# A change to a kernel

A Trainium2 kernel in Tile for eight cores. Each change is traced through the code before it is run; then its result is given, and at the end why.

## The inputs

From the reference program:

~~~python
D_MODEL = 1024
BATCH = 1
SEQ = 512
DEPTH = 2
CHUNK = 64
EPS = 1e-6
NEG_INF = -1e30
ATTN_HEADS = 8
ATTN_KV_HEADS = 2
ATTN_GROUP = ATTN_HEADS // ATTN_KV_HEADS
ATTN_HEAD_DIM = 64
ATTN_WIDTH = ATTN_HEADS * ATTN_HEAD_DIM
ATTN_KV_WIDTH = ATTN_KV_HEADS * ATTN_HEAD_DIM
WINDOW = 128
WINDOW_CHUNKS = WINDOW // CHUNK
BAND = WINDOW_CHUNKS * CHUNK
NUM_BUCKETS = 32
MAX_DISTANCE = 128
POOL_WIDTH = D_MODEL // 2
POOL_WINDOWS = (2, 4, 8, 16)
POOL_GROUPS = len(POOL_WINDOWS)
POOL_GROUP_DIM = POOL_WIDTH // POOL_GROUPS
SSM_WIDTH = D_MODEL
SSM_HEAD_DIM = 64
SSM_HEADS = SSM_WIDTH // SSM_HEAD_DIM
SSM_GROUPS = 4
SSM_HEADS_PER_GROUP = SSM_HEADS // SSM_GROUPS
SSM_STATE = 128
SSM_CONV = 4
SSM_CHUNK = CHUNK
SSM_CONV_DIM = SSM_WIDTH + 2 * SSM_GROUPS * SSM_STATE
N_BRANCHES = 3
IN_WIDTH = sum(IN_SPLITS)
kernel_name = "hybrid_gated_streaming_block"
_drawn_inputs = setup_float32
def setup_float32(seed: int = 0) -> dict:
    key = jax.random.key(0)
    ks = jax.random.split(key, 24)
    f32 = jnp.float32
    def nrm(k, shape, sc):
        return jax.random.normal(k, shape, f32) * sc
    dt0 = jnp.exp(jax.random.uniform(ks[12], (DEPTH, SSM_HEADS), f32, float(np.log(1e-3)), float(np.log(1e-1))))
    return {
        'x': nrm(ks[0], (BATCH, SEQ, D_MODEL), 1.0),
        'c': nrm(ks[1], (BATCH, D_MODEL), 1.0),
        'w_ada': nrm(ks[2], (DEPTH, D_MODEL, 3 * D_MODEL), 0.5 * D_MODEL ** -0.5),
        'b_ada': nrm(ks[3], (DEPTH, 3 * D_MODEL), 0.02),
        'norm_w': 1.0 + nrm(ks[4], (DEPTH, D_MODEL), 0.02),
        'w_in': nrm(ks[5], (DEPTH, D_MODEL, IN_WIDTH), D_MODEL ** -0.5),
        'rel_bias': nrm(ks[6], (NUM_BUCKETS, ATTN_HEADS), 0.5),
        'attn_sinks': nrm(ks[7], (DEPTH, ATTN_HEADS), 1.0),
        'pool_w': nrm(ks[8], (DEPTH, POOL_GROUPS, POOL_GROUP_DIM, POOL_GROUP_DIM), POOL_GROUP_DIM ** -0.5),
        'pool_scale': 1.0 + nrm(ks[9], (DEPTH, POOL_WIDTH), 0.1),
        'conv_w': nrm(ks[10], (DEPTH, SSM_CONV, SSM_CONV_DIM), SSM_CONV ** -0.5),
        'conv_b': nrm(ks[11], (DEPTH, SSM_CONV_DIM), 0.02),
        'dt_bias': dt0 + jnp.log(-jnp.expm1(-dt0)),
        'a_log': jnp.log(jax.random.uniform(ks[13], (DEPTH, SSM_HEADS), f32, 1.0, 16.0)),
        'd_skip': 1.0 + nrm(ks[14], (DEPTH, SSM_HEADS), 0.1),
        'ssm_norm_w': 1.0 + nrm(ks[15], (DEPTH, SSM_WIDTH), 0.02),
        'w_pa': nrm(ks[16], (DEPTH, ATTN_WIDTH, D_MODEL), ATTN_WIDTH ** -0.5),
        'w_pb': nrm(ks[17], (DEPTH, POOL_WIDTH, D_MODEL), POOL_WIDTH ** -0.5),
        'w_pc': nrm(ks[18], (DEPTH, SSM_WIDTH, D_MODEL), SSM_WIDTH ** -0.5),
        'w_out': nrm(ks[19], (DEPTH, D_MODEL, D_MODEL), D_MODEL ** -0.5),
        'final_norm_w': 1.0 + nrm(ks[20], (D_MODEL,), 0.02),
    }
def setup_float32(seed=0):
    import zlib
    import numpy as np
    out = dict(_drawn_inputs(seed))
    spreads = {}
    factors = {'norm_w': 6.944,
     'rel_bias': 4.758,
     'attn_sinks': 8.0,
     'pool_scale': 4.02,
     'conv_b': 64.0,
     'd_skip': 200.0,
     'ssm_norm_w': 192.149,
     'final_norm_w': 27.304,
     'a_log': 2.864}
    for name, (base, spread) in spreads.items():
        noise = np.random.default_rng([zlib.crc32(name.encode()), seed]).standard_normal(out[name].shape)
        drawn = base * np.exp(spread * noise) if base else spread * noise
        out[name] = __import__('jax').numpy.asarray(drawn.astype(out[name].dtype))
    for name, factor in factors.items():
        out[name] = (out[name] * factor).astype(out[name].dtype)
    return out
def setup_inputs():
    return {k: jnp.asarray(v).astype(jnp.bfloat16) for k, v in setup_float32(0).items()}
~~~

## The kernel

This version passes the check below. Parts that the changes do not touch are left out, as marked.

~~~python
import numpy as np
import ml_dtypes
from concourse import bass, mybir
AF = mybir.ActivationFunctionType
OP = mybir.AluOpType
AX = mybir.AxisListType
BF = mybir.dt.bfloat16
F32 = mybir.dt.float32
EIGHT = ("core_a", "core_b", "hbm")
ALL = [list(range(8))]
EPS = 1e-6
def input_shard_spec():
    return {
# ... lines 14 to 16 left out
        "rel_bias": (None, EIGHT),
        "attn_sinks": (None, EIGHT),
        "dt_bias": (None, EIGHT),
        "a_log": (None, EIGHT),
        "d_skip": (None, EIGHT),
    }
def _consts():
    i = np.arange(128)
    ident = np.eye(128)
    tri = (i[:, None] <= i[None, :]).astype(np.float64)
    upper = (i[:, None] > i[None, :]).astype(np.float64)
    neg = np.where(i[:, None] > i[None, :], -1e30, 0.0)
    ones = np.ones((128, 128))
    return np.concatenate([ident, tri, upper, neg, ones], axis=1).astype(ml_dtypes.bfloat16)
def _pool_tables():
# ... lines 32 to 34 left out
    for g, w in enumerate((2, 4, 8, 16)):
# ... lines 36 to 48 left out
    b = ret + np.where(n < max_exact, n, large)
    return (np.arange(32)[:, None] == b[None, :]).astype(ml_dtypes.bfloat16)
def kernel(tc, ins, outs):
    nc = tc.nc
    from contextlib import ExitStack
    ET = mybir.EngineType
    with ExitStack() as st:
        sb = st.enter_context(tc.sbuf_pool(name="sb", bufs=1))
        wk = st.enter_context(tc.sbuf_pool(name="wk", bufs=1))
        pp = st.enter_context(tc.psum_pool(name="pp", bufs=1))
        st.enter_context(tc.manual_schedule(engines={ET.PE, ET.Activation, ET.DVE, ET.Pool, ET.SP}))
        _body(tc, nc, ins, outs, sb, wk, pp)
# ... lines 61 to 66 stand in the diff
    def bc3(ap, n, t=64):
        return ap.unsqueeze(2).to_broadcast([ap.shape[0], n, t])
    c_d = nc.inline_tensor(_consts(), name="k_consts")
    pool_d = nc.inline_tensor(_pool_tables(), name="k_pool")
    oh_d = nc.inline_tensor(_bucket_onehot(), name="k_onehot")
    f_d = nc.dram_tensor("k_fscratch", [64, 256], BF)
    ccol = sb.tile([128, 8], BF, name="ccol")
    bcol = sb.tile([128, 2, 3], BF, name="bcol")
    x_rows = sb.tile([64, 1024], BF, name="x_rows")
# ... lines 76 to 81 stand in the diff
    rb = sb.tile([32, 1], BF, name="rb")
    def row_bcast(t, off, n, npart):
        return bass.AP(tensor=t, offset=off, ap=[[0, npart], [1, n]])
    def ada_src(l, h):
# ... lines 86 to 109 stand in the diff
    ones = cst[:, 512:640]
    w_in = ins["w_in"]
    W = []
    pieces = []
    def piece(dst, src):
        pieces.append((dst, src))
    for l in range(2):
        wv = w_in[l].rearrange("(k p) c -> p k c", p=128)
        w = {}
        for nm, n in (("A", 258), ("x", 128), ("BC", 256), ("z", 128), ("gg", 128), ("gl", 384)):
            w[nm] = sb.tile([128, 8, n], BF, name=f"w{nm}{l}")
        w["pool"] = sb.tile([128, 8, 128], BF, name=f"wpool{l}")
        for nm in ("ab", "c", "o"):
            w[nm] = sb.tile([128, 8, 1024], BF, name=f"w{nm}", tag=f"w{nm}")
        W.append(w)
        piece(w["A"][:, :, 192:256], wv[:, :, bass.ds(1280 + pid * 64, 64)])
        piece(w["A"][:, :, 64:192], (wv, 512 + pid4 * 64, 128, 64))
        piece(w["A"][:, :, 256:258], wv[:, :, bass.ds(5376 + pid * 2, 2)])
        piece(w["A"][:, :, 0:64], wv[:, :, bass.ds(pid * 64, 64)])
        piece(w["x"][:], wv[:, :, bass.ds(3328 + pid * 128, 128)])
        piece(w["BC"][:, :, 0:128], wv[:, :, bass.ds(4352 + pid2 * 128, 128)])
        piece(w["BC"][:, :, 128:256], wv[:, :, bass.ds(4864 + pid2 * 128, 128)])
        piece(w["gg"][:], (wv, 768 + pid * 64, 1024, 64))
        piece(w["z"][:], wv[:, :, bass.ds(2304 + pid * 128, 128)])
        for h in range(2):
            piece(w["gl"][:, 4 * h:4 * h + 4], wv[:, 4 * h:4 * h + 4, bass.ds(5392 + pid * 384, 384)])
        piece(w["pool"][64:128], ins["pool_w"][l].rearrange("g (h c) d -> c (g h) d", h=2))
        for p0, nm in ((64, "w_pb"), (0, "w_pa")):
# ... lines 138 to 151 stand in the diff
            if fed[0] >= len(pieces):
                return
            dst, src = pieces[fed[0]]
            fed[0] += 1
            if isinstance(src, tuple):
                wv, off, step, n_ = src
                src = wv[:, :, bass.ds(off, step + n_)].rearrange("p k c -> p k c")
                a = src[:, :, 0:n_]
                b = src[:, :, step:step + n_]
                half = dst.shape[2] // 2
                for d_, s_ in ((dst[:, :, 0:half], a), (dst[:, :, half:], b)):
                    i = nc.sync.dma_start(out=d_, in_=s_)
                    if after is not None:
                        tc.add_manual_dep(i.ins, after.ins.name, SYNC, reason="meter")
                continue
# ... lines 167 to 178 stand in the diff
    r_y = [sb.tile([128, 8, 64], BF, name=f"r_y{l}") for l in range(2)]
    r_g = [sb.tile([128, 8, 192], BF, name=f"r_g{l}") for l in range(2)]
    r_o = sb.tile([128, 8, 512], BF, name="r_o")
    shared = [t[:] for t in r_mod + r_h[0] + r_h[1] + r_ab + r_y + r_g + [r_o]]
    with tc.collective(replica_groups=ALL, shared_outs=shared, sems=13) as cc:
        sem_i = [0]
        def exch(dst, src, **kw):
            sem = cc.sems[sem_i[0]]
            sem_i[0] += 1
            r = cc.remote_dma_broadcast_einops(dst, src, remote_sem=sem, **kw)
            cc.wait_inc(sem, 16, acquire=[dst])
        def gather(dst, src):
            f = "f" if len(src.shape) == 2 else "f g"
            exch(dst, src, repeat=f"R p {f} -> S p R {f}")
        def alltoall(dst, src):
            exch(dst, src, rearrange="R P S F -> S P R F")
        def ps(shape, tag, dt=F32):
            return pp.tile(shape, dt, name=tag, tag=tag, bufs={"mm": 3, "sm": 3, "tp": 2}[tag])
        def mm512():
            return ps([128, 512], "mm")
        def sm512():
            return ps([128, 512], "sm")
        def warm(n):
# ... lines 202 to 207 stand in the diff
        cact = sb.tile([128, 8, 2], BF, name="cact")
        V.tensor_copy(cact[:, :, 0], cf[:])
        V.tensor_tensor(out=cact[:, :, 1], in0=cf[:], in1=cact[:, :, 0], op=OP.subtract)
        mods = {}
        pcol = sb.tile([128, 128], F32, name="pcol")
        def modulation(l):
            mp = ps([128, 3, 2], "tp")
            for j in range(3):
                for k in range(8):
                    T.matmul(mp[:, j, :], lhsT=ada[l][:, k, 128 * j:128 * j + 128], rhs=cact[:, k, :],
                             start=(k == 0), stop=(k == 7))
            ms = wk.tile([128, 3], F32, name=f"ms{l}")
            V.tensor_tensor(out=ms[:], in0=mp[:, :, 0], in1=bcol[:, l, :], op=OP.add)
            i = V.tensor_tensor(out=ms[:], in0=mp[:, :, 1], in1=ms[:], op=OP.add)
            gather(r_mod[l][:], ms[:])
            return i
        def mod_finish(l):
            mt = r_mod[l][:].rearrange("p r j -> p (r j)")
            A = sb.tile([128, 8], F32, name=f"A{l}")
            V.scalar_tensor_tensor(out=A[:], in0=mt[:, 8:16], scalar=1.0, in1=pcol[:, 14 + 8 * l:22 + 8 * l],
                                   op0=OP.add, op1=OP.mult)
            gt = sb.tile([128, 8], F32, name=f"gt{l}")
# ... lines 230 to 240 stand in the diff
                for i, k in enumerate(idx[g]):
                    T.matmul(rp[:, g, :], lhsT=ones, rhs=sq[:, k, :], start=(i == 0), stop=(i == len(idx[g]) - 1))
            return rp
        def rstd_fin(rp, n, cnt):
            lt = wk.tile([128, n, 64], F32, name=f"lt{n}")
            S.activation(lt[:], rp[:], AF.Ln, scale=1.0 / cnt, bias=eps[:, 0:1])
            rs = wk.tile([128, n, 64], F32, name=f"rs{n}")
            S.activation(rs[:], lt[:], AF.Exp, scale=-0.5)
            return rs
        def x_stat():
            sq = wk.tile([128, 8, 64], BF, name="sq")
# ... lines 252 to 264 stand in the diff
            V.tensor_tensor(out=xa[:], in0=xT[:], in1=bc3(A, 8), op=OP.mult)
            for h in range(2):
                hm = slice(4 * h, 4 * h + 4)
                rbc = rs[:].to_broadcast([128, 4, 64])
                emit(h, hm, xa, rbc, shift)
        def emit_h(l):
            def go(h, hm, xa, rbc, shift):
                hs = wk.tile([128, 4, 64], BF, name=f"hs{h}")
                V.tensor_tensor(out=xa[:, hm], in0=xa[:, hm], in1=rbc, op=OP.mult)
                mods["h"] = V.tensor_tensor(out=hs[:], in0=xa[:, hm], in1=bc3(shift[:, hm], 4), op=OP.add)
# ... lines 275 to 312 stand in the diff
            gt = mods[l][2]
            rh = r_h[l]
            def hk(k):
                return rh[k // 4][:, :, k % 4, :]
            def proj(wt, c0, p=None, ks=range(8)):
# ... lines 318 to 327 stand in the diff
                    pv = tmp[b // 2][:, 130 * (b % 2):130 * (b % 2) + 130]
                    for k in ks:
                        for e in range(2):
# ... lines 331 to 337 stand in the diff
            G.memset(Ve[64:128, 0, :], 0.0)
            dtx = wk.tile([128, 4, 2], F32, name="dtx")
            for half in range(2):
                hs_ = slice(2 * half, 2 * half + 2)
                pv = tmp[half][:, 0:260].rearrange("p (b c) -> p b c", b=2)
                V.tensor_tensor(out=dtx[:, hs_, :], in0=pv[:, :, 128:130],
                                in1=bc[:, 2 + 2 * l:4 + 2 * l].unsqueeze(1).to_broadcast([128, 2, 2]), op=OP.add)
            dab = wk.tile([128, 8], F32, name="dab")
            x8 = dtx[:].rearrange("p b h -> p (b h)")
# ... lines 347 to 352 stand in the diff
                S.copy(Vo[:, hs_, :], pv[:, :, 0:64])
# ... lines 354 to 395 stand in the diff
            for b in range(4):
                q0 = qT[:, 128 * b:128 * b + 64]
                q1 = qT[:, 128 * b + 64:128 * b + 128]
                T.matmul(sv[0:64, b, 0:64], lhsT=q0, rhs=kT[:, 128 * b:128 * b + 64], start=False, stop=False)
# ... lines 400 to 409 stand in the diff
            mx = wk.tile([128, 4], F32, name="mx")
            V.tensor_reduce(out=mx[:], in_=sv, op=OP.max, axis=AX.X)
            nm_ = wk.tile([128, 4], F32, name="nm")
            V.tensor_scalar(out=nm_[:], in0=mx[:], scalar1=bc[:, l:l + 1], scalar2=-1.0, op0=OP.max, op1=OP.mult)
            P = wk.tile([128, 4, 128], BF, name="P")
            den = wk.tile([128, 4], F32, name="den")
            for b in range(4):
# ... lines 417 to 454 stand in the diff
                T.matmul(op_[0:64, 128 * b + 64:128 * b + 128], lhsT=Vo[:, b, :], rhs=PT[:, b, 64:128], start=True, stop=True)
            for b in range(4):
                blk = op_[64:128, 128 * b:128 * b + 128]
# ... lines 458 to 509 stand in the diff
                    V.scalar_tensor_tensor(out=run[:, b, hq], in0=run[:, b - 1, hq], scalar=ctot[:, b, h:h + 1],
# ... lines 511 to 529 stand in the diff
            for g in range(4):
                for ho in range(2):
# ... lines 532 to 550 stand in the diff
            sqy = wk.tile([128, 8, 64], BF, name="sq")
            S.activation(sqy[:], ry[:], AF.Square)
            yn = wk.tile([128, 8, 64], BF, name="yn")
            V.tensor_tensor(out=yn[:], in0=ry[:], in1=bc3(pcol[:, 30 + 8 * l:38 + 8 * l], 8), op=OP.mult)
            pa, pb = sm512(), sm512()
            def pab(ms_):
                for m in ms_:
# ... lines 558 to 569 stand in the diff
            mb = wk.tile([128, 8, 64], F32, name="xa")
# ... lines 571 to 578 stand in the diff
                hm = slice(4 * half, 4 * half + 4)
                for mm in range(4):
                    m = 4 * half + mm
                    for r in range(8):
                        T.matmul(pc[:, 64 * mm:64 * mm + 64], lhsT=w["c"][:, r, 128 * m:128 * m + 128], rhs=yn[:, r, :],
                                 start=(r == 0), stop=(r == 7))
                mc = wk.tile([128, 4, 64], F32, name="mc")
# ... lines 586 to 598 stand in the diff
                V.tensor_tensor(out=dx[:], in0=po[h][:, 0:256].rearrange("p (m t) -> p m t", m=4), in1=bc3(gt[:, hm], 4), op=OP.mult)
                V.tensor_tensor(out=xT[:, hm], in0=xT[:, hm], in1=dx[:], op=OP.add)
            rpx = x_stat()
            rsx = rstd_fin(rpx, 1, 1024)
# ... lines 603 to 610 stand in the diff
        ot_ps = ps([128, 4, 128], "tp", BF)
        of = wk.tile([128, 8, 64], BF, name="yn")
        def emit_o(h, hm, xa, rbc, shift):
            V.tensor_tensor(out=of[:, hm], in0=xa[:, hm], in1=rbc, op=OP.mult)
            for k in range(4 * h, 4 * h + 4):
                T.transpose(ot_ps[64 * h:64 * h + 64, k % 4, :], of[:, k, :], ident)
        norm_apply(pcol[:, 46:54], None, rsx, emit_o)
        s_o = sb.tile([128, 512], BF, name="s_o")
        V.tensor_copy(s_o[:], ot_ps[:].rearrange("p k d -> p (k d)"))
        gather(r_o[:], s_o[:])
    ov = outs[0][0].rearrange("(r p) (h d) -> h p r d", p=64, h=2)
    for h in range(2):
        nc.sync.dma_start(out=ov[h], in_=r_o[64 * h:64 * h + 64])
~~~

## The check

Each version is built for the chip and then run in the instruction-level simulator with its race detector on. The run must end, and the outputs must be finite and agree with the reference within bounds. A version can fail by a data race, a semaphore race, a deadlock, NaN or inf, wrong values, a read of memory that it has not written, or a refusal by the build. The simulator fills memory that was never written with NaN and refuses most reads of bytes that still belong to an earlier tile. Tile gives a tile its slot at its first write; tiles of one tag take their slots in the order in which the code first writes them, while other ready work may be reordered; a deadlock over slots is found when the kernel is built.

## Change 1, to the kernel above

~~~diff
--- before.py
+++ after.py
@@ -61,6 +61,8 @@
 def _body(tc, nc, ins, outs, sb, wk, pp):
     V, S, G, T = nc.vector, nc.scalar, nc.gpsimd, nc.tensor
     pid = nc.sync.partition_id()
+    pg = nc.gpsimd.partition_id()
+    pg2 = nc.gpsimd.snap(pg // 2)
     pid2 = nc.sync.snap(pid // 2)
     pid4 = nc.sync.snap(pid // 4)
     SYNC = mybir.DependencyInfo(mybir.DependencyClass.Sync, mybir.DependencyReason.DATA)
@@ -76,6 +78,7 @@
     cst = sb.tile([128, 640], BF, name="cst")
     ada = [sb.tile([128, 8, 384], BF, name=f"ada{l}") for l in range(2)]
     rows = sb.tile([128, 128], BF, name="rows")
+    rows2 = sb.tile([32, 128], BF, name="rows2")
     bc_bf = sb.tile([128, 16], BF, name="bc_bf")
     ptab = sb.tile([128, 3, 128], BF, name="ptab")
     oh = sb.tile([32, 256], BF, name="oh")
@@ -86,24 +89,29 @@
         return ins["w_ada"][l].rearrange("(k p) c -> p k c", p=128)[:, 4 * h:4 * h + 4, :]
     S.dma_start(out=ccol[:], in_=ins["c"][0].rearrange("(r f) -> f r", f=128))
     nc.sync.dma_start(out=ada[0][:, 0:4], in_=ada_src(0, 0))
-    nc.sync.dma_start(out=x_rows[:], in_=ins["x"][0])
     nc.sync.dma_start(out=ada[0][:, 4:8], in_=ada_src(0, 1))
     S.dma_start(out=cst[:], in_=c_d[:, :])
+    nc.sync.dma_start(out=x_rows[:], in_=ins["x"][0])
     S.dma_start(out=bcol[:], in_=ins["b_ada"].rearrange("l (r f) -> f l r", f=128))
+    junk = sb.tile([128, 512], BF, name="junk")
+    V.memset(junk[:], 0.0)
     V.memset(rows[:], 0.0)
+    V.memset(rows2[:], 0.0)
     V.memset(bc_bf[:], 0.0)
     eps = sb.tile([128, 1], F32, name="eps")
     V.memset(eps[:], EPS)
-    junk = sb.tile([128, 512], BF, name="junk")
-    V.memset(junk[:], 0.0)
     S.preload_act_table_set("silu_and_others")
     G.dma_start(out=rows[14:30, :], in_=ins["norm_w"].rearrange("l (r f) -> (l r) f", f=128))
     G.dma_start(out=rows[30:46, :], in_=ins["ssm_norm_w"].rearrange("l (r f) -> (l r) f", f=128))
     G.dma_start(out=rows[46:54, :], in_=ins["final_norm_w"].rearrange("(r f) -> r f", f=128))
     for rep in range(2):
         G.dma_start(out=rows[84:100, 64 * rep:64 * rep + 64], in_=ins["pool_scale"].rearrange("l (r f) -> (l r) f", f=64))
-    G.dma_start(out=rb[:], in_=ins["rel_bias"][:, :])
-    G.dma_start(out=oh[:], in_=oh_d[:, :])
+    S.dma_start(out=rb[:], in_=ins["rel_bias"][:, :])
+    S.dma_start(out=oh[:], in_=oh_d[:, :])
+    S.dma_start(out=bc_bf[:, 0:2], in_=row_bcast(ins["attn_sinks"], 0, 2, 128))
+    S.dma_start(out=bc_bf[:, 2:6], in_=row_bcast(ins["dt_bias"], 0, 4, 128))
+    S.dma_start(out=bc_bf[:, 6:10], in_=row_bcast(ins["a_log"], 0, 4, 128))
+    S.dma_start(out=bc_bf[:, 10:14], in_=row_bcast(ins["d_skip"], 0, 4, 128))
     ident = cst[:, 0:128]
     tri = cst[:, 128:256]
     upper = cst[:, 256:384]
@@ -138,14 +146,13 @@
             sv = ins[nm][l].rearrange("(r p) n -> p r n", p=64)
             for h in range(2):
                 piece(w["ab"][p0:p0 + 64, 4 * h:4 * h + 4], sv[:, 4 * h:4 * h + 4])
-        if l == 0:
-            for h in range(2):
-                piece(ada[1][:, 4 * h:4 * h + 4], ada_src(1, h))
         for nm, src in (("c", "w_pc"), ("o", "w_out")):
             sv = ins[src][l].rearrange("(r p) n -> p r n", p=128)
             for h in range(4):
                 piece(w[nm][:, 2 * h:2 * h + 2], sv[:, 2 * h:2 * h + 2])
-    n_l0 = 11 + 1 + 4 + 2 + 8
+        if l == 0:
+            for h in range(2):
+                piece(ada[1][:, 4 * h:4 * h + 4], ada_src(1, h))
     fed = [0]
     def feed(n, after=None):
         for _ in range(n):
@@ -167,12 +174,7 @@
             i = nc.sync.dma_start(out=dst, in_=src)
             if after is not None:
                 tc.add_manual_dep(i.ins, after.ins.name, SYNC, reason="meter")
-    feed(4)
-    offs = (pid * 128, 1024 + pid2 * 128, 1536 + pid2 * 128)
-    for gi in range(3):
-        nc.sync.dma_start(out=rows[54 + 8 * gi:62 + 8 * gi, :],
-                          in_=ins["conv_w"].rearrange("l t c -> (l t) c")[:, bass.ds(offs[gi], 128)])
-        nc.sync.dma_start(out=rows[78 + 2 * gi:80 + 2 * gi, :], in_=ins["conv_b"][:, bass.ds(offs[gi], 128)])
+    feed(2)
     r_mod = [sb.tile([128, 8, 3], F32, name=f"r_mod{l}") for l in range(2)]
     r_h = [[sb.tile([128, 8, 4, 64], BF, name=f"r_h{l}{i}") for i in range(2)] for l in range(2)]
     r_ab = [sb.tile([128, 8, 128], BF, name=f"r_ab{l}") for l in range(2)]
@@ -202,6 +204,7 @@
             p = ps([128, 512], "tp")
             for _ in range(n):
                 T.matmul(p[:], lhsT=junk[:, 0:128], rhs=junk[:], start=True, stop=True)
+        warm(8)
         cf = sb.tile([128, 8], F32, name="cf")
         S.activation(cf[:], ccol[:], AF.Silu)
         S.preload_act_table_set("natural_log_exp_and_others")
@@ -230,11 +233,6 @@
             V.tensor_scalar(out=gt[:], in0=mt[:, 16:24], scalar1=0.5, scalar2=None, op0=OP.mult)
             mods[l] = (A, mt[:, 0:8], gt)
         xT = sb.tile([128, 8, 64], F32, name="xT")
-        warm(4)
-        xt_ps = ps([128, 8, 64], "tp", BF)
-        for k in range(8):
-            T.transpose(xt_ps[:, k, :], x_rows[:, 128 * k:128 * k + 128], ident[0:64, 0:64])
-        V.tensor_copy(xT[:], xt_ps[:])
         def rstd_of(sq, idx, n, cnt):
             rp = ps([128, n, 64], "tp")
             for g in range(n):
@@ -252,13 +250,36 @@
             for h in range(2):
                 S.activation(sq[:, 4 * h:4 * h + 4], xT[:, 4 * h:4 * h + 4], AF.Square)
             return rstd_of(sq, [range(8)], 1, 1024)
-        rp0 = x_stat()
-        rs0 = rstd_fin(rp0, 1, 1024)
         i_mod0 = modulation(0)
         feed(2, i_mod0)
+        xt_ps = ps([128, 8, 64], "tp", BF)
+        for k in range(8):
+            T.transpose(xt_ps[:, k, :], x_rows[:, 128 * k:128 * k + 128], ident[0:64, 0:64])
+        V.tensor_copy(xT[:], xt_ps[:])
         pcol_ps = ps([128, 128], "tp", BF)
         T.transpose(pcol_ps[:], rows[:], ident)
         V.tensor_copy(pcol[:], pcol_ps[:])
+        rp0 = x_stat()
+        rs0 = rstd_fin(rp0, 1, 1024)
+        feed(1, i_mod0)
+        offs = (pg * 128, 1024 + pg2 * 128, 1536 + pg2 * 128)
+        for gi in range(3):
+            G.dma_start(out=rows2[8 * gi:8 * gi + 8, :],
+                        in_=ins["conv_w"].rearrange("l t c -> (l t) c")[:, bass.ds(offs[gi], 128)])
+            G.dma_start(out=rows2[24 + 2 * gi:26 + 2 * gi, :], in_=ins["conv_b"][:, bass.ds(offs[gi], 128)])
+        F_ps = ps([64, 256], "tp")
+        T.matmul(F_ps[:], lhsT=rb[:, 0:1].to_broadcast([32, 64]), rhs=oh[:], start=True, stop=True)
+        F_sb = sb.tile([64, 256], BF, name="F_sb")
+        S.copy(F_sb[:], F_ps[:])
+        S.dma_start(out=f_d[:, :], in_=F_sb[:])
+        bias = sb.tile([128, 4, 128], BF, name="bias")
+        def toep(off, n):
+            return bass.AP(tensor=f_d, offset=off, ap=[[255, 64], [1, n]])
+        b1 = sb.tile([128, 128], BF, name="b1")
+        S.dma_start(out=b1[0:64, 0:64], in_=toep(127, 64))
+        S.dma_start(out=b1[0:64, 64:128], in_=toep(63, 64))
+        S.dma_start(out=b1[64:128, 0:128], in_=toep(63, 128))
+        warm(8)
         mod_finish(0)
         def norm_apply(A, shift, rs, emit):
             xa = wk.tile([128, 8, 64], F32, name="xa")
@@ -275,38 +296,26 @@
                 gather(r_h[l][h][:], hs[:])
             return go
         norm_apply(mods[0][0][:], mods[0][1], rs0, emit_h(0))
-        feed(3, mods["h"])
-        warm(8)
-        S.dma_start(out=bc_bf[:, 0:2], in_=row_bcast(ins["attn_sinks"], 0, 2, 128))
-        S.dma_start(out=bc_bf[:, 2:6], in_=row_bcast(ins["dt_bias"], 0, 4, 128))
-        S.dma_start(out=bc_bf[:, 6:10], in_=row_bcast(ins["a_log"], 0, 4, 128))
-        for l in range(2):
-            for h in range(2):
-                S.dma_start(out=bc_bf[64 * h:64 * h + 64, 10 + l:11 + l], in_=row_bcast(ins["d_skip"], 2 * l + h, 1, 64))
+        feed(2, mods["h"])
         nc.sync.dma_start(out=ptab[:], in_=pool_d[bass.ds(pid2, 1)].rearrange("g p a b -> (g p) a b"))
+        warm(6)
+        pcol2_ps = ps([128, 32], "tp", BF)
+        T.transpose(pcol2_ps[:], rows2[:], ident[0:32, 0:32])
+        pcol2 = sb.tile([128, 32], F32, name="pcol2")
+        V.tensor_copy(pcol2[:], pcol2_ps[:])
         bc = sb.tile([128, 16], F32, name="bc")
         V.tensor_copy(bc[:], bc_bf[:])
         negA = sb.tile([128, 4], F32, name="negA")
         S.activation(negA[:], bc[:, 6:10], AF.Exp)
         V.tensor_scalar(out=negA[:], in0=negA[:], scalar1=-1.0, scalar2=None, op0=OP.mult)
-        F_ps = ps([64, 256], "tp")
-        T.matmul(F_ps[:], lhsT=rb[:, 0:1].to_broadcast([32, 64]), rhs=oh[:], start=True, stop=True)
-        F_sb = sb.tile([64, 256], BF, name="F_sb")
-        V.tensor_copy(F_sb[:], F_ps[:])
-        S.dma_start(out=f_d[:, :], in_=F_sb[:])
-        bias = sb.tile([128, 4, 128], BF, name="bias")
-        def toep(off, n):
-            return bass.AP(tensor=f_d, offset=off, ap=[[255, 64], [1, n]])
-        b1 = sb.tile([128, 128], BF, name="b1")
-        S.dma_start(out=b1[0:64, 0:64], in_=toep(127, 64))
-        S.dma_start(out=b1[0:64, 64:128], in_=toep(63, 64))
-        S.dma_start(out=b1[64:128, 0:128], in_=toep(63, 128))
         G.tensor_copy(bias[:], b1[:].unsqueeze(1).to_broadcast([128, 4, 128]))
         G.memset(bias[0:64, 0, 64:128], -1e30)
         ddg = []
         for l in range(2):
             dd = sb.tile([128, 128], BF, name=f"ddg{l}")
-            G.tensor_scalar(out=dd[:], in0=ident, scalar1=bc[:, 10 + l:11 + l], scalar2=None, op0=OP.mult)
+            for h in range(2):
+                hp = slice(64 * h, 64 * h + 64)
+                G.tensor_scalar(out=dd[hp], in0=ident[hp], scalar1=bc[hp, 10 + 2 * l + h:11 + 2 * l + h], scalar2=None, op0=OP.mult)
             ddg.append(dd)
         def layer(l):
             w = W[l]
@@ -318,10 +327,11 @@
                 if p is None:
                     p = mm512()
                 for k in ks:
-                    T.matmul(p[:], lhsT=wt[:, k, c0:c0 + 128], rhs=hk(k), start=(k == 0), stop=(k == 7))
+                    proj.last = T.matmul(p[:], lhsT=wt[:, k, c0:c0 + 128], rhs=hk(k), start=(k == 0), stop=(k == 7))
                 return p
             tmp = [sm512(), sm512()]
-            qk, px = mm512(), mm512()
+            qk, px, pB = mm512(), mm512(), mm512()
+            pC = ps([128, 512], "tp")
             for hf in range(2):
                 ks = range(4 * hf, 4 * hf + 4)
                 for b in range(4):
@@ -331,7 +341,12 @@
                             T.matmul(pv[64 * e:64 * e + 64, :], lhsT=rh[hf][:, 2 * b + e, k % 4, :], rhs=w["A"][:, k, 128:258],
                                      start=(k == 0 and b % 2 == 0), stop=(k == 7), skip_group_check=True)
                 proj(w["A"], 0, qk, ks)
+                feed(1, proj.last)
                 proj(w["x"], 0, px, ks)
+                proj(w["BC"], 0, pB, ks)
+                feed(1, proj.last)
+                proj(w["BC"], 128, pC, ks)
+            feed(1, proj.last)
             u_tm = wk.tile([128, 4, 64], BF, name="u_tm")
             Vo = wk.tile([128, 4, 64], BF, name="Vo")
             Ve = wk.tile([128, 4, 64], BF, name="Ve")
@@ -347,6 +362,18 @@
             S.activation(dab[:], x8, AF.Abs)
             S.activation(dab[:], dab[:], AF.Exp, scale=-1.0)
             S.activation(dab[:], dab[:], AF.Ln, bias=1.0)
+            dt = wk.tile([128, 4, 2], F32, name="dt")
+            V.scalar_tensor_tensor(out=dt[:].rearrange("p b h -> p (b h)"), in0=x8, scalar=0.0, in1=dab[:], op0=OP.max, op1=OP.add)
+            dA = wk.tile([128, 4, 2], F32, name="dA")
+            V.tensor_tensor(out=dA[:], in0=dt[:], in1=negA[:, 2 * l:2 * l + 2].unsqueeze(1).to_broadcast([128, 4, 2]), op=OP.mult)
+            dh = wk.tile([128, 2, 4, 2], BF, name="dh")
+            V.tensor_copy(dh[:, 0], dA[:])
+            V.tensor_tensor(out=dh[:, 1], in0=dA[:], in1=dh[:, 0], op=OP.subtract)
+            dhv = [dh[:, i].rearrange("p b h -> p (b h)") for i in range(2)]
+            UA = wk.tile([128, 2, 8, 128], BF, name="UA")
+            for i in range(2):
+                G.tensor_tensor(out=UA[:, i], in0=upper.unsqueeze(1).to_broadcast([128, 8, 128]),
+                                in1=dhv[i].unsqueeze(2).to_broadcast([128, 8, 128]), op=OP.mult)
             for half in range(2):
                 hs_ = slice(2 * half, 2 * half + 2)
                 pv = tmp[half][:, 0:260].rearrange("p (b c) -> p b c", b=2)
@@ -354,42 +381,34 @@
                 S.copy(u_tm[:, hs_, :], pv[:, :, 64:128])
             G.tensor_copy(Ve[0:64, :, :], Vo[0:64, :, :])
             G.tensor_copy(Ve[64:128, 1:4, :], Vo[64:128, 0:3, :])
-            dt = wk.tile([128, 4, 2], F32, name="dt")
-            V.scalar_tensor_tensor(out=dt[:].rearrange("p b h -> p (b h)"), in0=x8, scalar=0.0, in1=dab[:], op0=OP.max, op1=OP.add)
-            dA = wk.tile([128, 4, 2], F32, name="dA")
-            V.tensor_tensor(out=dA[:], in0=dt[:], in1=negA[:, 2 * l:2 * l + 2].unsqueeze(1).to_broadcast([128, 4, 2]), op=OP.mult)
-            dh = wk.tile([128, 2, 4, 2], BF, name="dh")
-            V.tensor_copy(dh[:, 0], dA[:])
-            i_dh = V.tensor_tensor(out=dh[:, 1], in0=dA[:], in1=dh[:, 0], op=OP.subtract)
-            feed(3, i_dh)
-            dhv = [dh[:, i].rearrange("p b h -> p (b h)") for i in range(2)]
-            UA = wk.tile([128, 2, 8, 128], BF, name="UA")
-            for i in range(2):
-                G.tensor_tensor(out=UA[:, i], in0=upper.unsqueeze(1).to_broadcast([128, 8, 128]),
-                                in1=dhv[i].unsqueeze(2).to_broadcast([128, 8, 128]), op=OP.mult)
             qT = wk.tile([64, 512], BF, name="qT")
             kT = wk.tile([64, 512], BF, name="kT")
-            V.tensor_scalar(out=qT[:], in0=qk[0:64, :], scalar1=0.125, scalar2=None, op0=OP.mult)
+            S.activation(qT[:], qk[0:64, :], AF.Copy, scale=0.125)
             V.tensor_copy(kT[:], qk[64:128, :])
-            def conv(p, gi):
-                def wc(t):
-                    col = 54 + 8 * gi + 4 * l + t
-                    return pcol[:, col:col + 1]
-                bcl = 78 + 2 * gi + l
+            def conv_a(p, gi):
+                bcl = 24 + 2 * gi + l
+                c3 = 8 * gi + 4 * l + 3
                 acc = wk.tile([128, 512], F32, name=f"acc{gi}")
-                S.activation(acc[:], p[:], AF.Identity, scale=wc(3), bias=pcol[:, bcl:bcl + 1])
+                S.activation(acc[:], p[:], AF.Identity, scale=pcol2[:, c3:c3 + 1], bias=pcol2[:, bcl:bcl + 1])
+                return acc
+            def conv_t(p, acc, gi):
                 for t in (2, 1, 0):
                     sft = 3 - t
-                    i = V.scalar_tensor_tensor(out=acc[:, sft:512], in0=p[:, 0:512 - sft], scalar=wc(t), in1=acc[:, sft:512],
-                                               op0=OP.mult, op1=OP.add)
-                return acc, i
+                    ct = 8 * gi + 4 * l + t
+                    V.scalar_tensor_tensor(out=acc[:, sft:512], in0=p[:, 0:512 - sft], scalar=pcol2[:, ct:ct + 1],
+                                           in1=acc[:, sft:512], op0=OP.mult, op1=OP.add)
             def silu(acc, gi):
                 a = wk.tile([128, 512], BF, name=f"act{gi}")
                 S.activation(a[:], acc[:], AF.Silu)
                 return a
-            pB = proj(w["BC"], 0)
-            acx, i_cx = conv(px, 0)
-            feed(3, i_cx)
+            acx = conv_a(px, 0)
+            conv_t(px, acx, 0)
+            acB = conv_a(pB, 1)
+            acC = conv_a(pC, 2)
+            dsm = ps([128, 3, 8], "tp")
+            for j, m in enumerate((upper, ones, tri)):
+                for i in range(2):
+                    T.matmul(dsm[:, j, :], lhsT=m, rhs=dhv[i], start=(i == 0), stop=(i == 1))
             sp = sm512()
             sv = sp[:].rearrange("p (b j) -> p b j", b=4)
             T.matmul(sp[:], lhsT=ident, rhs=bias[:].rearrange("p b j -> p (b j)"), start=True, stop=False)
@@ -400,10 +419,6 @@
                 if b:
                     T.matmul(sv[0:64, b, 64:128], lhsT=q0, rhs=kT[:, 128 * b - 64:128 * b], start=False, stop=(b == 3))
                 T.matmul(sv[64:128, b, :], lhsT=q1, rhs=kT[:, 128 * b:128 * b + 128], start=False, stop=(b == 3))
-            dsm = ps([128, 3, 8], "tp")
-            for j, m in enumerate((upper, ones, tri)):
-                for i in range(2):
-                    T.matmul(dsm[:, j, :], lhsT=m, rhs=dhv[i], start=(i == 0), stop=(i == 1))
             dec = wk.tile([128, 3, 4, 2], F32, name="dec")
             S.activation(dec[:].rearrange("p a b h -> p a (b h)"), dsm[:], AF.Exp)
             dstate, ctot, eac = dec[:, 0], dec[:, 1], dec[:, 2]
@@ -417,38 +432,41 @@
                 S.activation(P[:, b, :], sv[:, b, :], AF.Exp, bias=nm_[:, b:b + 1], accum_out=den[:, b:b + 1])
             es = wk.tile([128, 4], F32, name="es")
             S.activation(es[:], nm_[:], AF.Exp, bias=bc[:, l:l + 1])
-            pC = proj(w["BC"], 128)
-            acB, i_cB = conv(pB, 1)
-            feed(2, i_cB)
-            V.tensor_tensor(out=den[:], in0=den[:], in1=es[:], op=OP.add)
-            V.reciprocal(den[:], den[:])
-            for b in range(4):
-                V.tensor_scalar(out=P[:, b, :], in0=P[:, b, :], scalar1=den[:, b:b + 1], scalar2=None, op0=OP.mult)
+            conv_t(pB, acB, 1)
+            gg = proj(w["gg"], 0)
+            feed(2, proj.last)
             DC = []
             for h in range(2):
                 p = sm512()
                 for b in range(4):
                     for i in range(2):
-                        T.matmul(p[:, 128 * b:128 * b + 128], lhsT=UA[:, i, 2 * b + h, :], rhs=tri,
-                                 start=(i == 0), stop=(i == 1))
+                        i_d = T.matmul(p[:, 128 * b:128 * b + 128], lhsT=UA[:, i, 2 * b + h, :], rhs=tri,
+                                       start=(i == 0), stop=(i == 1))
                 e = wk.tile([128, 512], BF, name=f"DC{h}")
                 S.activation(e[:], p[:], AF.Exp)
                 DC.append(e)
-            gg = proj(w["gg"], 0)
-            acC, i_cC = conv(pC, 2)
-            feed(2, i_cC)
+            feed(2, i_d)
             S.preload_act_table_set("silu_and_others")
             xa_ = silu(acx, 0)
             Ba = silu(acB, 1)
+            V.tensor_tensor(out=den[:], in0=den[:], in1=es[:], op=OP.add)
+            V.reciprocal(den[:], den[:])
+            for b in range(4):
+                V.tensor_scalar(out=P[:, b, :], in0=P[:, b, :], scalar1=den[:, b:b + 1], scalar2=None, op0=OP.mult)
+            conv_t(pC, acC, 2)
             Ca = silu(acC, 2)
+            zp = proj(w["z"], 0)
+            feed(2, proj.last)
             pt_ps = ps([128, 4, 128], "tp", BF)
             for b in range(4):
                 T.transpose(pt_ps[:, b, :], P[:, b, :], ident)
             PT = wk.tile([128, 4, 128], BF, name="PT")
             V.tensor_copy(PT[:], pt_ps[:])
-            zp = proj(w["z"], 0)
             sgg = wk.tile([128, 512], BF, name="sgg")
             S.activation(sgg[:], gg[:], AF.Silu)
+            tx = ps([128, 4, 128], "tp", BF)
+            for b in range(4):
+                T.transpose(tx[:, b, :], xa_[:, 128 * b:128 * b + 128], ident)
             op_ = sm512()
             for b in range(4):
                 T.matmul(op_[0:64, 128 * b:128 * b + 64], lhsT=Ve[:, b, :], rhs=PT[:, b, 0:64], start=True, stop=True)
@@ -458,52 +476,39 @@
                 T.matmul(blk, lhsT=u_tm[:, b, :], rhs=ptab[:, 0 if b == 0 else 1, :], start=True, stop=(b == 0))
                 if b:
                     T.matmul(blk, lhsT=u_tm[:, b - 1, :], rhs=ptab[:, 2, :], start=False, stop=True)
-            tx = ps([128, 4, 128], "tp", BF)
-            for b in range(4):
-                T.transpose(tx[:, b, :], xa_[:, 128 * b:128 * b + 128], ident)
             tb = ps([128, 4, 128], "tp", BF)
             for b in range(4):
                 T.transpose(tb[:, b, :], Ba[:, 128 * b:128 * b + 128], ident)
             cb = sm512()
             for b in range(4):
-                T.matmul(cb[:, 128 * b:128 * b + 128], lhsT=Ba[:, 128 * b:128 * b + 128], rhs=Ca[:, 128 * b:128 * b + 128],
-                         start=True, stop=True)
-            s_ab = wk.tile([128, 8, 128], BF, name="s_ab")
-            G.memset(s_ab[0:64, :, 64:128], 0.0)
-            V.tensor_tensor(out=s_ab[0:64, :, 0:64], in0=op_[0:64, :].rearrange("p (s t) -> p s t", s=8),
-                            in1=sgg[0:64, :].rearrange("p (s t) -> p s t", s=8), op=OP.mult)
-            i_ab = V.tensor_copy(s_ab[64:128, :, 0:64], op_[64:128, :].rearrange("p (s t) -> p s t", s=8))
-            G.tensor_copy(s_ab[64:128, :, 64:128], sgg[64:128, :].rearrange("p (s t) -> p s t", s=8))
-            alltoall(r_ab[l][:], s_ab[:])
-            feed(2, i_ab)
+                i_c = T.matmul(cb[:, 128 * b:128 * b + 128], lhsT=Ba[:, 128 * b:128 * b + 128], rhs=Ca[:, 128 * b:128 * b + 128],
+                               start=True, stop=True)
+            feed(1, i_c)
             xc = wk.tile([128, 4, 2, 64], BF, name="xc")
             V.tensor_tensor(out=xc[:], in0=tx[:].rearrange("p b (h q) -> p b h q", h=2),
                             in1=dt[:].unsqueeze(3).to_broadcast([128, 4, 2, 64]), op=OP.mult)
             xd = wk.tile([128, 4, 2, 64], BF, name="xd")
             V.tensor_tensor(out=xd[:], in0=xc[:], in1=dstate.unsqueeze(3).to_broadcast([128, 4, 2, 64]), op=OP.mult)
             Bt = wk.tile([128, 4, 128], BF, name="Bt")
-            V.tensor_copy(Bt[:], tb[:])
-            sz = wk.tile([128, 512], BF, name="sz")
-            S.activation(sz[:], zp[:], AF.Silu)
+            S.copy(Bt[:], tb[:])
+            cbm = wk.tile([128, 4, 128], BF, name="cbm")
+            V.tensor_tensor(out=cbm[:], in0=cb[:].rearrange("p (b t) -> p b t", b=4),
+                            in1=tri.unsqueeze(1).to_broadcast([128, 4, 128]), op=OP.mult)
+            Wt = []
+            for h in range(2):
+                wt = wk.tile([128, 512], BF, name=f"Wt{h}")
+                V.tensor_tensor(out=wt[:], in0=cbm[:].rearrange("p b t -> p (b t)"), in1=DC[h][:], op=OP.mult)
+                Wt.append(wt)
+            stp = sm512()
+            for b in range(3):
+                T.matmul(stp[:, 128 * b:128 * b + 128], lhsT=Bt[:, b, :], rhs=xd[:, b].rearrange("p h q -> p (h q)"),
+                         start=True, stop=True)
             s_g = wk.tile([128, 8, 3, 64], BF, name="s_g")
             def gate(j):
                 p = proj(w["gl"], 128 * j)
                 return S.activation(s_g[:, :, j, :], p[:].rearrange("p (s t) -> p s t", s=8), AF.Tanh, scale=0.5)
-            gate(0)
-            cbm = wk.tile([128, 4, 128], BF, name="cbm")
-            V.tensor_tensor(out=cbm[:], in0=cb[:].rearrange("p (b t) -> p b t", b=4),
-                            in1=tri.unsqueeze(1).to_broadcast([128, 4, 128]), op=OP.mult)
-            stp = sm512()
-            for b in range(3):
-                T.matmul(stp[:, 128 * b:128 * b + 128], lhsT=Bt[:, b, :], rhs=xd[:, b].rearrange("p h q -> p (h q)"),
-                         start=True, stop=True)
-            Wt = []
-            for h in range(2):
-                wt = wk.tile([128, 512], BF, name=f"Wt{h}")
-                V.tensor_tensor(out=wt[:], in0=cbm[:].rearrange("p b t -> p (b t)"), in1=DC[h][:], op=OP.mult)
-                Wt.append(wt)
             run = wk.tile([128, 3, 128], F32, name="run")
-            V.tensor_copy(run[:].rearrange("p b q -> p (b q)"), stp[:, 0:384])
+            S.copy(run[:].rearrange("p b q -> p (b q)"), stp[:, 0:384])
             for b in range(1, 3):
                 for h in range(2):
                     hq = slice(64 * h, 64 * h + 64)
@@ -511,19 +516,40 @@
                                            in1=run[:, b, hq], op0=OP.mult, op1=OP.add)
             prev = wk.tile([128, 3, 128], BF, name="prev")
             V.tensor_copy(prev[:], run[:])
+            gate(0)
+            feed(2, proj.last)
+            s_ab = wk.tile([128, 8, 128], BF, name="s_ab")
+            G.memset(s_ab[0:64, :, 64:128], 0.0)
+            V.tensor_tensor(out=s_ab[0:64, :, 0:64], in0=op_[0:64, :].rearrange("p (s t) -> p s t", s=8),
+                            in1=sgg[0:64, :].rearrange("p (s t) -> p s t", s=8), op=OP.mult)
+            S.copy(s_ab[64:128, :, 0:64], op_[64:128, :].rearrange("p (s t) -> p s t", s=8))
+            G.tensor_copy(s_ab[64:128, :, 64:128], sgg[64:128, :].rearrange("p (s t) -> p s t", s=8))
+            alltoall(r_ab[l][:], s_ab[:])
             yp = sm512()
             T.matmul(yp[:], lhsT=ddg[l][:], rhs=xa_[:], start=True, stop=False, skip_group_check=True)
             for b in range(4):
                 for h in range(2):
                     o = yp[64 * h:64 * h + 64, 128 * b:128 * b + 128]
                     T.matmul(o, lhsT=xc[:, b, h, :], rhs=Wt[h][:, 128 * b:128 * b + 128], start=False, stop=False, skip_group_check=True)
-            gate(1)
             zo = sm512()
             for b in range(1, 4):
                 T.matmul(zo[:, 128 * (b - 1):128 * b], lhsT=Ca[:, 128 * b:128 * b + 128], rhs=prev[:, b - 1, :], start=True, stop=True)
+            sz = wk.tile([128, 512], BF, name="sz")
+            S.activation(sz[:], zp[:], AF.Silu)
+            gate(1)
+            feed(1, proj.last)
             ze = wk.tile([128, 3, 2, 64], BF, name="ze")
             V.tensor_tensor(out=ze[:], in0=zo[:, 0:384].rearrange("p (b h q) -> p b h q", b=3, h=2),
                             in1=eac[:, 1:4].unsqueeze(3).to_broadcast([128, 3, 2, 64]), op=OP.mult)
+            for b in range(1, 4):
+                T.matmul(yp[:, 128 * b:128 * b + 128], lhsT=ze[:, b - 1].rearrange("p h q -> p (h q)"), rhs=ident,
+                         start=False, stop=(b == 3), skip_group_check=True)
+            s_y = wk.tile([128, 8, 64], BF, name="s_y")
+            i_y = V.tensor_tensor(out=s_y[:].rearrange("p s t -> p (s t)"), in0=yp[:], in1=sz[:], op=OP.mult)
+            alltoall(r_y[l][:], s_y[:])
+            i_g = gate(2)
+            alltoall(r_g[l][:], s_g[:].rearrange("p s j t -> p s (j t)"))
+            feed(1, i_g)
             rab = r_ab[l]
             mxp = sm512()
             mv = mxp[64:128, :].rearrange("p (r t) -> p r t", r=8)
@@ -532,19 +558,10 @@
                     for hi in range(2):
                         T.matmul(mv[:, 2 * g + ho, :], lhsT=w["pool"][64:128, 2 * g + hi, 64 * ho:64 * ho + 64],
                                  rhs=rab[64:128, 2 * g + hi, 0:64], start=(hi == 0), stop=(hi == 1))
-            for b in range(1, 4):
-                T.matmul(yp[:, 128 * b:128 * b + 128], lhsT=ze[:, b - 1].rearrange("p h q -> p (h q)"), rhs=ident,
-                         start=False, stop=(b == 3), skip_group_check=True)
-            s_y = wk.tile([128, 8, 64], BF, name="s_y")
-            i_y = V.tensor_tensor(out=s_y[:].rearrange("p s t -> p (s t)"), in0=yp[:], in1=sz[:], op=OP.mult)
-            alltoall(r_y[l][:], s_y[:])
-            feed(2, i_y)
             yb = wk.tile([128, 8, 64], BF, name="yb")
             V.tensor_tensor(out=yb[64:128], in0=mv, in1=bc3(pcol[64:128, 84 + 8 * l:92 + 8 * l], 8), op=OP.mult)
             V.tensor_tensor(out=yb[64:128], in0=yb[64:128], in1=rab[64:128, :, 64:128], op=OP.mult)
-            i_g = gate(2)
-            alltoall(r_g[l][:], s_g[:].rearrange("p s j t -> p s (j t)"))
-            feed(2, i_g)
+            feed(1, i_g)
             rg = r_g[l][:].rearrange("p r (j t) -> p (r j) t", j=3)
             ry = r_y[l]
             S.preload_act_table_set("natural_log_exp_and_others")
@@ -558,12 +575,12 @@
                     for r in range(8):
                         T.matmul(pa[:, 64 * m:64 * m + 64], lhsT=w["ab"][0:64, r, 128 * m:128 * m + 128], rhs=rab[0:64, r, 0:64],
                                  start=(r == 0), stop=(r == 7))
-                        T.matmul(pb[:, 64 * m:64 * m + 64], lhsT=w["ab"][64:128, r, 128 * m:128 * m + 128], rhs=yb[64:128, r, :],
+                        pab.last = T.matmul(pb[:, 64 * m:64 * m + 64], lhsT=w["ab"][64:128, r, 128 * m:128 * m + 128], rhs=yb[64:128, r, :],
                                  start=(r == 0), stop=(r == 7))
-            pab(range(0, 4))
             rpy = rstd_of(sqy, [(2 * g, 2 * g + 1) for g in range(4)], 4, 256)
             rs = rstd_fin(rpy, 4, 256)
-            pab(range(4, 8))
+            pab(range(0, 8))
+            feed(1, pab.last)
             V.tensor_tensor(out=yn[:].rearrange("p (g h) t -> p g h t", h=2), in0=yn[:].rearrange("p (g h) t -> p g h t", h=2),
                             in1=rs[:].unsqueeze(2).to_broadcast([128, 4, 2, 64]), op=OP.mult)
             ma = wk.tile([128, 8, 64], F32, name="ma")
@@ -571,8 +588,6 @@
             V.scalar_tensor_tensor(out=ma[:], in0=rg[:, 0:8, :], scalar=1.0, in1=pa[:].rearrange("p (m t) -> p m t", m=8), op0=OP.add, op1=OP.mult)
             V.scalar_tensor_tensor(out=mb[:], in0=rg[:, 8:16, :], scalar=1.0, in1=pb[:].rearrange("p (m t) -> p m t", m=8), op0=OP.add, op1=OP.mult)
             V.tensor_tensor(out=ma[:], in0=ma[:], in1=mb[:], op=OP.add)
-            if l == 0:
-                modulation(1)
             mrg = [wk.tile([128, 4, 64], BF, name=f"mrg{h}") for h in range(2)]
             for half in range(2):
                 pc = mm512()
@@ -586,13 +601,15 @@
                 V.scalar_tensor_tensor(out=mc[:], in0=rg[:, 16 + 4 * half:20 + 4 * half, :], scalar=1.0,
                                        in1=pc[:, 0:256].rearrange("p (m t) -> p m t", m=4), op0=OP.add, op1=OP.mult)
                 i_m = V.tensor_tensor(out=mrg[half][:], in0=mc[:], in1=ma[:, hm, :], op=OP.add)
-            feed(4, i_m)
+            feed(2, i_m)
             po = [mm512(), mm512()]
             for kh in range(2):
                 for m in range(8):
                     for k in range(4 * kh, 4 * kh + 4):
                         T.matmul(po[m // 4][:, 64 * (m % 4):64 * (m % 4) + 64], lhsT=w["o"][:, k, 128 * m:128 * m + 128],
                                  rhs=mrg[kh][:, k % 4, :], start=(k == 0 and m % 4 == 0), stop=(k == 7), skip_group_check=True)
+            if l == 0:
+                feed(5, modulation(1))
             for h in range(2):
                 hm = slice(4 * h, 4 * h + 4)
                 dx = wk.tile([128, 4, 64], F32, name="mc")
@@ -603,8 +620,8 @@
             if l == 0:
                 mod_finish(1)
                 norm_apply(mods[1][0][:], mods[1][1], rsx, emit_h(1))
-                feed(3, mods["h"])
-                warm(12)
+                feed(2, mods["h"])
+                warm(10)
             return rsx
         layer(0)
         rsx = layer(1)
~~~

### Trace

1. Hunks in order.
- `pg`, `pg2`: gpsimd copies of the core id.
- `rows2` [32,128] BF is added, 256 B per partition.
- Startup DMAs are reordered, `rows2` is zeroed, and the `rb`, `oh`, `bc_bf` loads move to the ACT queue. `d_skip` now fills columns 10:14.
- The `ada[1]` pieces go behind `c` and `o`. `feed(4)` becomes `feed(2)`, and the SP conv loads go.
- A `warm(8)` is added, the x transpose and statistics move after `modulation(0)`, and conv loads go to G. The bias table is built earlier.
- `pcol2` (F32 [128,32]) is added, and `ddg` is built in halves.
- Layer: `pB` (mm) and `pC` (now tp) are projected early. `conv` splits into `conv_a` and `conv_t`. Gates, `s_ab`, `yp` and pool matmuls are reordered, and several copies move to ACT.
- `modulation(1)` moves behind `po`, and most feeds are recounted.

2. Are weights fed before they are read? Layer 0 pieces: A 0–3, x 4, BC 5–6, gg 7, z 8, gl 9–10, pool 11, ab 12–15, c 16–19, o 20–23, `ada[1]` 24–25. Layer 1 adds 24 (26–49), 50 in all. Running count: `feed(2)`=2, after `modulation(0)` 4, `feed(1, i_mod0)` 5, after `emit_h(0)` 7. The layer's first loop reads A, x, BC (0–6), all fed. Its four feeds give 11, the one behind it 12; after gg 14, after `i_d` 16, after z 18, after cb 19, after `gate(0)` 21, after `gate(1)` 22, then 23 and 24. So z (8) is fed before `zp`, gl before `gate(0)`, ab before `pab`, o before `po`. `feed(1, pab.last)` gives 25 and `feed(2, i_m)` 27, so 24 and 25 precede `modulation(1)`.

3. Layer 1: `feed(5, modulation(1))` gives 32 and `feed(2, mods["h"])` 34. A is 26–29, x 30, BC 31–32, gg 33, so the first loop is covered. Its four feeds reach 38 (z, gl, pool) and the fifth 39, ab's first. Later: 41, 43, 45, 46, 48, 49, 50; ab (38–41) is in before `pab`, c (42–45) before `pc`, o (46–49) before `po`. The shared `wab` slot is first rewritten by piece 38, after layer 0's `pab` in code order; c and o follow likewise. No SP write waits for a read that is queued behind that SP write.

4. Do the meter dependencies close a cycle? SP waits on `i_m`, which needs `pc`, fed at 16–19 long before. `modulation(1)` on PE needs pieces 24, 25, whose meters are `pab.last` and `i_m`; both precede it. Each `proj.last` matmul reads only earlier pieces. No cycle.

5. New conv table. `V.memset(rows2[:], 0.0)` precedes the G loads. For gi=0, 1, 2 the weight rows are 0–7, 8–15, 16–23 and the bias rows 24–25, 26–27, 28–29. `c3 = 8 * gi + 4 * l + 3` reaches at most 23, and `bcl = 24 + 2 * gi + l` at most 29. `(l t)` order matches 4*l+t. The offsets repeat the old ones with the gpsimd id. The transpose takes 32 partitions to [128,32] with a 32×32 identity. `V.tensor_copy(pcol2[:], pcol2_ps[:])` precedes `layer(0)`. Rows 54–83 of `rows` stay zeroed and nothing printed reads those `pcol` columns now.

6. `d_skip`: the local shape is [2,2] by the shard spec, so flat 2*l+h lands in column 10+2l+h, what the `ddg` loop reads. Input, scalar and output all use `hp`, on SBUF, legal for GpSimd. `bc` copies `bc_bf` after those DMAs; `negA` uses columns 6:10 as before.

7. tp (two banks) at startup: warm, mp, xt, pcol, rp0, F, warm, warm, pcol2. mp is freed by `ms`, xt by the `xT` copy, pcol by its copy, rp0 by the Ln, F by `S.copy(F_sb[:], F_ps[:])`. Each reader is queued without needing a later PE tile. `warm(8)` reads `junk`, zeroed before it.

8. tp in a layer: pC, dsm, pt, tx, tb, rpy, (mp), rpx, (warm). Could pC, held until `conv_t(pC, acC, 2)`, block tx? That DVE work needs `acC` (ACT, queued before the score exponentials) and pC. Ahead of it on DVE stand `mx`, `nm_`, `den` and the P scaling, which need sp, ACT exponentials and `bc`, none needing pt or tx. `PT` comes behind it on DVE and frees a bank for tb. It closes.

9. mm (three banks): qk, px, pB, gg, zp, gate 0, 1, 2, pc, pc, po, po. gg takes qk's bank after the qT and kT copies; zp px's after `conv_t(px, acx, 0)`; gate 0 pB's after `conv_t(pB, acB, 1)`. Gate 1 needs `sgg`, gate 2 needs gate 0's tanh, which is queued on ACT before `sz` and gate 1's tanh. Both depend only on older projections.

10. sm (three banks): tmp, tmp, sp, DC p, DC p, op_, cb, stp, yp, zo, mxp, pa, pb. yp and zo take the banks of cb and stp, whose readers are `cbm` and the ACT `run` copy. The `s_ab` writes, which free op_, stand behind `prev` and gate 0's tanh; `prev` needs the ACT `run` copy of stp, and stp and gate 0 precede yp on PE. mxp and pa need those writes and `ze`, pb needs `s_y`. `ze` precedes `s_y` on DVE, as the ze matmuls require. Closed.

11. Accumulation: yp opens over the whole bank, then adds the Wt and ze products with `start=False`; zo is another bank. The Trainium skill's PSUM page says a matmul without `first_mm` adds where the bit is set, so moving the ze products does no harm. qk, px, pB, pC each have their own bank, k 0..7 in order.

12. ACT operands: `S.copy` from PSUM to SBUF is legal, and qT uses the free scale before the function, which the ScalarE page states for ACTIVATE. Silu and tanh stay behind the silu preload, Ln and Exp behind the natural-log one. Silus of acx, acB and acC follow their taps in code; `sz` now follows gate 0's tanh, in the same set.

13. Exchanges: r_mod0, two r_h, ab, y, g, r_mod1, two r_h, ab, y, g, o: 13 against `sems=13`, same order on every core. G's conv loads precede the r_h gathers and need no later tile. `f_d` keeps its write directly before its three reads on the ACT queue; the hazard is whether that DRAM pair is ordered, and the diff leaves both accesses and their queue alone.

14. UA on G moves up between the Ve memset and the Ve copies; it needs `dh`, which needs `dab`, which ACT computes ahead of `Vo`. No cycle. SBUF grows by `rows2` and `pcol2`, 384 B before padding.

15. No fault is found. The riskiest access is pC held in a tp bank across the scores; DVE's `conv_t(pC, acC, 2)` standing ahead of `V.tensor_copy(PT[:], pt_ps[:])` closes it. The residual risk lies in builder behaviour over reordered slots and in the unprinted lines. The forecast is a pass.

Verdict before the run: it passes the check (chance of passing: 82 in 100).

### Result

The version passed the check.

## Why change 1 passed

A near version read memory that it had not written, or went out of bounds:

~~~text
concourse.bass_interp.WorkerFailure: Worker process crashed during simulation: 1 (exit code 1), 2 (exit code 1), 3 (exit code 1), 4 (exit code 1), 5 (exit code 1), 7 (exit code 1), 8 (exit code 1)
Worker 1 raised RuntimeError: Attempt to read data for sbuf tensor ada1_114 (id: 11) accessed memory that's uninitialized
(The other workers' errors are in this exception's `raised`, and on stderr.)
~~~

From that version to this one:

~~~diff
--- before.py
+++ after.py
@@ -446,5 +446,5 @@
                 S.activation(e[:], p[:], AF.Exp)
                 DC.append(e)
-            feed(1, i_d)
+            feed(2, i_d)
             S.preload_act_table_set("silu_and_others")
             xa_ = silu(acx, 0)
@@ -457,5 +457,5 @@
             Ca = silu(acC, 2)
             zp = proj(w["z"], 0)
-            feed(1, proj.last)
+            feed(2, proj.last)
             pt_ps = ps([128, 4, 128], "tp", BF)
             for b in range(4):
@@ -518,5 +518,5 @@
             V.tensor_copy(prev[:], run[:])
             gate(0)
-            feed(1, proj.last)
+            feed(2, proj.last)
             s_ab = wk.tile([128, 8, 128], BF, name="s_ab")
             G.memset(s_ab[0:64, :, 64:128], 0.0)
@@ -581,5 +581,5 @@
             rs = rstd_fin(rpy, 4, 256)
             pab(range(0, 8))
-            feed(2, pab.last)
+            feed(1, pab.last)
             V.tensor_tensor(out=yn[:].rearrange("p (g h) t -> p g h t", h=2), in0=yn[:].rearrange("p (g h) t -> p g h t", h=2),
                             in1=rs[:].unsqueeze(2).to_broadcast([128, 4, 2, 64]), op=OP.mult)
@@ -610,5 +610,5 @@
                                  rhs=mrg[kh][:, k % 4, :], start=(k == 0 and m % 4 == 0), stop=(k == 7), skip_group_check=True)
             if l == 0:
-                feed(4, modulation(1))
+                feed(5, modulation(1))
             for h in range(2):
                 hm = slice(4 * h, 4 * h + 4)
@@ -621,5 +621,5 @@
                 mod_finish(1)
                 norm_apply(mods[1][0][:], mods[1][1], rsx, emit_h(1))
-                feed(3, mods["h"])
+                feed(2, mods["h"])
                 warm(10)
             return rsx
~~~

The easiest place to break is the second half of `ada[1]`. The change moves it behind `c` and `o`, so it becomes pieces 24 and 25, and `modulation(1)` reads all eight k slices. In `feed(5, modulation(1))` Python runs the argument first, so that call's own feeds come too late; 26 pieces must already be fed.

In the near version, layer 0 stands at 14 after the `gg` feed. It then runs 15 (`i_d`), 16 (z), 17 (`i_c`), 18 (`gate(0)`), 19 (`gate(1)`), 20 and 21 (`i_g` twice), 23 (`pab.last`), 25 (`i_m`). Pieces 0 to 24 are fed, and piece 25, `ada[1][:, 4:8]`, is not. The matmuls from k = 4 on therefore stand before its write in the code. That fits the message naming `ada1_114` as uninitialized; the message does not name the reader, but the code reads `ada` only in `modulation`, and `ada[1]` only in `modulation(1)`.

Here the three feeds raised to 2 add three and `feed(1, pab.last)` takes one back: 16, 18, 19, 21, 22, 23, 24, 25, 27. Piece 25 goes out at `feed(2, i_m)`, before `modulation(1)`, with one piece to spare. The rule comes from the code and the message: a piece must be fed before the code that reads it.

The trace in hindsight. Step 2 decided it: "`feed(2, i_m)` 27, so 24 and 25 precede `modulation(1)`" is exact, and the near version stands at 25 there. One statement in step 1 is false, without effect on the verdict: the `bc_bf` loads do not move to the ACT queue, because the removed lines already issue them with `S.dma_start`; of the loads named there only `rb` and `oh` change queue, and the `bc_bf` loads move earlier on the same queue. Step 15 named pC's bank as the riskiest access; the near run shows that the feed count was the tight place, with a margin of one piece.

The pass settles for the simulator the doubts left open in steps 13 and 15: the order of the `f_d` write and its three reads raised no report, and the tp, mm and sm slots built without deadlock. Step 13 rested on an unchanged queue rather than on a line that orders the pair, and step 15 left builder behaviour over slots and unprinted lines as a guess. The run does not settle the chip.

To carry over. When weight loads are issued by a running count and a change reorders the list or the counts, total the pieces fed before each reader, and count a feed whose argument is the reader as coming after it.
